# A change to a kernel

A Trainium2 kernel in Tile. Each change is traced through the code before it is run; then its result is given, and at the end why.

## The inputs

From the reference program:

~~~python
D_MODEL = 1024
BATCH = 1
SEQ = 256
DEPTH = 1
HEAD_DIM = 64
N_HEADS = D_MODEL // HEAD_DIM
N_HEADS_SB = N_HEADS // 2
N_HEADS_DIL = N_HEADS - N_HEADS_SB
D_SB = N_HEADS_SB * HEAD_DIM
D_DIL = N_HEADS_DIL * HEAD_DIM
DIL_PATTERNS = ((128, 1), (512, 4), (2048, 16))
BLOCK = 128
N_BUCKETS = 32
MAX_DISTANCE = 2048
N_EXPERTS = 16
N_GROUPS = 4
EXPERTS_PER_GROUP = N_EXPERTS // N_GROUPS
TOP_K = 2
D_FF_EXPERT = 1024
ALPHA = (2.0 * DEPTH) ** 0.25
BETA = (8.0 * DEPTH) ** -0.25
LN_EPS = 1e-5
NEG_INF = -1e30
kernel_name = "hymba_style_sb_dilated_grouped_moe_deepnorm"
_drawn_inputs = setup_inputs
def setup_inputs(seed: int = 0) -> dict:
    key = jax.random.key(seed)
    ks = jax.random.split(key, 20)
    f32 = jnp.float32
    d = D_MODEL
    s_in = d ** -0.5
    nrm = lambda k, shape: jax.random.normal(k, shape, f32)
    x = nrm(ks[0], (BATCH, SEQ, d))
    def qkv_cols(k, width):
        kq, kk, kv = jax.random.split(k, 3)
        return [nrm(kq, (DEPTH, d, width)) * s_in,
                nrm(kk, (DEPTH, d, width)) * s_in,
                nrm(kv, (DEPTH, d, width)) * (s_in * BETA)]
    w_in = jnp.concatenate(qkv_cols(ks[1], D_SB) + qkv_cols(ks[2], D_DIL), axis=-1)
    g_sb = 1.0 + 0.05 * nrm(ks[3], (DEPTH, D_SB))
    g_dil = 1.0 + 0.05 * nrm(ks[4], (DEPTH, D_DIL))
    w_out = nrm(ks[5], (DEPTH, d, d)) * (s_in * BETA)
    ln1_g = 1.0 + 0.05 * nrm(ks[6], (DEPTH, d))
    ln1_b = 0.02 * nrm(ks[7], (DEPTH, d))
    ln2_g = 1.0 + 0.05 * nrm(ks[8], (DEPTH, d))
    ln2_b = 0.02 * nrm(ks[9], (DEPTH, d))
    rel_bias = 0.5 * nrm(ks[10], (N_BUCKETS, N_HEADS_DIL))
    w_router = nrm(ks[11], (d, N_EXPERTS)) * s_in
    b_router = 0.01 * nrm(ks[12], (N_EXPERTS,))
    w_gate = nrm(ks[13], (DEPTH, N_EXPERTS, d, D_FF_EXPERT)) * s_in
    w_up = nrm(ks[14], (DEPTH, N_EXPERTS, d, D_FF_EXPERT)) * (s_in * BETA)
    w_down = nrm(ks[15], (DEPTH, N_EXPERTS, D_FF_EXPERT, d)) * (D_FF_EXPERT ** -0.5 * BETA)
    return {"x": x, "w_in": w_in, "g_sb": g_sb, "g_dil": g_dil, "w_out": w_out,
            "ln1_g": ln1_g, "ln1_b": ln1_b, "ln2_g": ln2_g, "ln2_b": ln2_b,
            "rel_bias": rel_bias, "w_router": w_router, "b_router": b_router,
            "w_gate": w_gate, "w_up": w_up, "w_down": w_down}
def setup_inputs(seed=0):
    import zlib
    import numpy as np
    out = dict(_drawn_inputs(seed))
    spreads = {}
    factors = {'ln2_b': 2.858, 'b_router': 6.426, 'g_sb': 2.72}
    for name, (base, spread) in spreads.items():
        noise = np.random.default_rng([zlib.crc32(name.encode()), seed]).standard_normal(out[name].shape)
        drawn = base * np.exp(spread * noise) if base else spread * noise
        out[name] = __import__('jax').numpy.asarray(drawn.astype(out[name].dtype))
    for name, factor in factors.items():
        out[name] = (out[name] * factor).astype(out[name].dtype)
    return out
~~~

## The kernel

This version passes the check below.

~~~python
import math
from collections import defaultdict
from contextlib import ExitStack
from functools import partial
import numpy as np
import concourse.bass as bass
import concourse.tile as tile
from concourse import bacc, bass_utils, mybir
from concourse.bass import ds
from concourse._compat import with_exitstack
F32 = mybir.dt.float32
I32 = mybir.dt.int32
AF = mybir.ActivationFunctionType
ALU = mybir.AluOpType
AX = mybir.AxisListType
D = 1024
T = 256
NT = T // 128
DH = 64
HG = 8
NP = HG // 2
NB = 32
MAX_DIST = 2048
PATTERNS = ((128, 1), (512, 4), (2048, 16))
E = 16
GRP = 4
EPG = E // GRP
FF = 1024
CAP = 64
ALPHA = 2.0 ** 0.25
LN_EPS = 1e-5
RMS_EPS = 1e-6
NEG = -1e30
C_ID, C_IOTA, C_EPS, C_N = 0, 128, 192, 194
R_EL, R_GW, R_LT, R_N = 0, 64, 80, 208
A_BD, A_MASK, A_REL, A_N = 0, 128, 512, 896
def constants():
    i = np.arange(128)
    c = np.zeros((128, C_N), np.float32)
    c[:, C_ID:C_ID + 128] = np.eye(128)
    c[:, C_IOTA:C_IOTA + CAP] = np.arange(1, CAP + 1)[None, :]
    c[:, C_EPS] = RMS_EPS
    c[:, C_EPS + 1] = LN_EPS
    r = np.zeros((128, R_N), np.float32)
    e = np.arange(EPG)
    r[:, R_EL:R_EL + 64] = np.tile((e[None, :] < e[:, None]).reshape(-1), GRP)[None, :]
    r[:, R_GW:R_GW + E] = np.repeat(np.arange(GRP, 0, -1), EPG)[None, :]
    r[:, R_LT:R_LT + 128] = i[:, None] < i[None, :]
    a = np.zeros((128, A_N), np.float32)
    a[:, A_BD:A_BD + 128] = (i[:, None] // DH == i[None, :] // DH) / DH
    strict = np.where(i[None, :] < i[:, None], 0.0, NEG)
    a[:, A_MASK:A_MASK + 384] = np.concatenate([strict, np.zeros((128, 128)), strict], 1)
    rel = a[:, A_REL:]
    d = 255 - np.arange(384)
    dp = np.maximum(d, 0)
    exact = NB // 2
    large = exact + (np.log(np.maximum(dp, 1).astype(np.float32) / np.float32(exact))
                     / np.float32(math.log(MAX_DIST / exact)) * (NB - exact)).astype(np.int32)
    bucket = np.where(dp < exact, dp, np.minimum(large, NB - 1))
    rel[bucket, np.arange(384)] = 1.0
    n = sum(((d >= 0) & (d <= w) & (d % r_ == 0)).astype(np.int32) for w, r_ in PATTERNS)
    rel[NB] = np.where(n > 0, np.log(np.maximum(n, 1).astype(np.float64)), NEG)
    return c, r, a
EARLY = 18
LATE = 3
ONCE = 2
W_IN, W_OUT = 12, 4
ALONE, PAIRED = 2, 96
FIRST = 8
LATER = 40
CUT = 128
PIECES = ((4, 4, 4, 4, 4), (4, 4, 4, 4, 2))
LAG = 3
BANKS = {"mm": 3, "z": 2, "tr": 1, "om": 2}
SPARE = 6
@with_exitstack
def trunk(ctx: ExitStack, tc: tile.TileContext, x, w_in, g_sb, g_dil, w_out, ln1_g, ln1_b, ln2_g, ln2_b,
          rel_bias, w_router, b_router, w_gate, w_up, w_down, cst_d, rou_d, att_d, out):
    nc = tc.nc
    x, out = x[0], out[0]
    w_in, w_out = w_in[0], w_out[0]
    w_exp = [w_gate[0], w_up[0], w_down[0]]
    def pool(stack, name, bufs=1, **kw):
        return stack.enter_context(tc.tile_pool(name=name, bufs=bufs, reuse_waits="tile", **kw))
    base = pool(ctx, "base")
    dram = pool(ctx, "dram", space=bass.MemoryType.DRAM)
    ps = pool(ctx, "ps", space=bass.MemoryType.PSUM)
    def bank(name):
        return ps.tile([128, 512], F32, name=name, bufs=BANKS[name])
    def follow(i, after, reason):
        tc.add_manual_dep(i.ins, after.ins.name, mybir.DependencyInfo(mybir.DependencyClass.NoSync,
                                                                      mybir.DependencyReason.DATA), reason=reason)
    late = []
    def slot(i):
        p = base if i < EARLY or i == EARLY + LATE else late[0]
        return p.tile([128, 2, D], F32, name=f"s{i}")
    OT, YS = EARLY + LATE, EARLY + LATE + 1
    def load_win(i, col, parts=(4, 4), between={}):
        src = w_in[:, col:col + 512].rearrange("(j p) f -> p j f", j=8)
        halves = [slot(2 * i + h).rearrange("p a b -> p (a b)").rearrange("p (j f) -> p j f", j=4) for h in range(2)]
        j = 0
        for n in parts:
            if j in between:
                between[j]()
            nc.sync.dma_start(halves[j // 4][:, j % 4:j % 4 + n], src[:, j:j + n])
            j += n
        return lambda j: halves[j // 4][:, j % 4]
    def warm(p, a, n, after=None):
        for i in range(n):
            i = nc.tensor.matmul(p[:, 0:128], a, a, start=True, stop=True)
            if after:
                follow(i, after, "in the wait that comes next")
    xs = base.tile([128, NT, D], F32, name="xs")
    cst = base.tile([128, C_N], F32, name="cst")
    def load_x(t, c):
        nc.sync.dma_start(xs[:, t, c * 512:(c + 1) * 512], x[t * 128:(t + 1) * 128, c * 512:(c + 1) * 512])
    load_x(0, 0)
    nc.scalar.dma_start(cst, cst_d)
    nc.scalar.preload_act_table_set("natural_log_exp_and_others")
    c_vs = load_win(0, 1024, (1, 1, 2, 2, 2), {2: lambda: load_x(0, 1)})
    load_x(1, 0)
    load_x(1, 1)
    ident = cst[:, C_ID:C_ID + 128]
    iota = cst[:, C_IOTA:C_IOTA + CAP]
    eps_rms = cst[:, C_EPS:C_EPS + 1]
    eps_ln = cst[:, C_EPS + 1:C_EPS + 2]
    ln_col = base.tile([128, 2, 8], F32, name="ln_col")
    ln1 = base.tile([128, 2, D], F32, name="ln1")
    pos1 = base.tile([128, NT, E], F32, name="pos1")
    gate = base.tile([128, NT, E], F32, name="gate")
    gate_ov = base.tile([128, NT, E], F32, name="gate_ov")
    cnt_i = base.tile([128, E], I32, name="cnt_i")
    most_i = base.tile([128, 1], I32, name="most_i")
    def picked(pair, t):
        pick = late[0].tile([128, 2, CAP], F32, name=f"pick{t}", bufs=1)
        i = nc.vector.tensor_tensor(pick, iota[:, None, :].to_broadcast([128, 2, CAP]),
                                    pos1[:, t, 2 * pair:2 * pair + 2][:, :, None].to_broadcast([128, 2, CAP]),
                                    op=ALU.is_equal)
        if pair:
            follow(i, turned[-1], "the pair before has been gathered")
        return pick.rearrange("p a b -> p (a b)")
    def gather(xp, t):
        pick = picked(0, t)
        for j in range(8):
            nc.tensor.matmul(xp[j // 4][:, j % 4 * 128:(j % 4 + 1) * 128], xs[:, t, j::8], pick,
                             start=t == 0 and j % 4 == 0, stop=t == NT - 1 and j % 4 == 3, skip_group_check=True)
    def turned_back(dst, src, j):
        return nc.vector.tensor_scalar(dst, src, ln_col[:, 0, j:j + 1], ln_col[:, 1, j:j + 1],
                                       op0=ALU.mult, op1=ALU.add)
    turned = []
    def by_model():
        return late[0].tile([128, 8, 128], F32, name="xg", bufs=1)
    def gathered(xp):
        xg = by_model()
        for j in range(8):
            turned.append(turned_back(xg[:, j], xp[j // 4][:, j % 4 * 128:(j % 4 + 1) * 128], j))
        return xg
    seq = [(e, m, j) for e in range(E) for m in range(3) for j in range(8)]
    starts = [*range(0, ALONE, 2), *range(ALONE + 1, PAIRED, 2), *range(PAIRED, len(seq), 2)]
    todo = [seq[n:n + 1 if n == PAIRED - 1 else n + 2] for n in starts]
    todo[-16:] = todo[-12:-4] + [[(e, 2, 2 * q)] for q in range(4) for e in (E - 2, E - 1)]
    order, rest = [], []
    ring = {}
    def source(e, m):
        return w_exp[m][e].rearrange("(p j) f -> p j f", j=8)
    def load_columns(s, e, q):
        s = s.rearrange("p a b -> p (a b)").rearrange("p (j f) -> p j f", j=8)
        src = source(e, 2)[:, :, q * 256:(q + 1) * 256]
        def part(s, src, lo, hi, n):
            for j in range(0, 8, n):
                nc.sync.dma_start(s[:, j:j + n, lo:hi], src[:, j:j + n, lo:hi])
        split = 256 - CUT if q == 3 else 256
        part(s, src, 0, split, PIECES[e - E][q])
        if e == E - 2:
            rest.append((s, src))
        elif split < 256:
            part(*rest[-1], split, 256, PIECES[0][4])
            part(s, src, split, 256, PIECES[1][4])
        return s
    def load(g, i, s=None):
        s = slot(i) if s is None else s
        e, m, j = g[0]
        if e >= E - 2 and m == 2:
            ring[e, j // 2] = load_columns(s, e, j // 2)
            return
        if len(g) == 2 and g[1] == (e, m, j + 1):
            nc.sync.dma_start(s, source(e, m)[:, j:j + 2])
        else:
            for a, (e, m, j) in enumerate(g):
                nc.sync.dma_start(s[:, a], source(e, m)[:, j])
        for a, row in enumerate(g):
            ring[row] = s[:, a], i if a == len(g) - 1 else None
    def load_next(i):
        if todo:
            load(todo.pop(0), i)
        else:
            order.append(i)
    def taken(row, refill=True):
        i = ring.pop(row)[1]
        if refill and i is not None and i < EARLY + LATE:
            load_next(i)
        return i
    def widened(p, row, xg, i):
        w = ring[row][0].rearrange("p (q c r) -> p c q r", c=2, r=4)
        j = row[2]
        for c in range(2):
            nc.tensor.matmul(p[c * CAP:(c + 1) * CAP], xg[:, j, i * CAP:(i + 1) * CAP], w[:, c],
                             start=j == 0, stop=j == 7)
    def ln_rows(dst, g, b):
        for i, v in enumerate((g, b)):
            nc.scalar.dma_start(dst[0:1, i], v)
            nc.gpsimd.partition_broadcast(dst[:, i], dst[0:1, i])
    with ExitStack() as mix:
        p_o = pool(mix, "p_o", side="right")
        oT = slot(OT).rearrange("p a b -> p (a b)").rearrange("p (n t) -> p n t", n=2 * NP)
        rou = p_o.tile([128, R_N], F32, name="rou")
        wr = p_o.tile([128, 8, E], F32, name="wr")
        br = p_o.tile([128, E], F32, name="br")
        g_row = p_o.tile([3 * HG, 128], F32, name="g_row")
        gT = p_o.tile([128, 3 * HG], F32, name="gT")
        ones = p_o.tile([128, 128], F32, name="ones")
        nc.vector.memset(ones, 1.0)
        warm(bank("tr"), ones, 6)
        with ExitStack() as att:
            sb = pool(att, "p_x", side="right")
            wk = pool(att, "att", 2)
            xT = sb.tile([128, 8, T], F32, name="xT")
            ac = wk.tile([128, A_N], F32, name="ac", bufs=1)
            nc.sync.dma_start(ac, att_d)
            nc.sync.dma_start(g_row[0:4], g_sb.rearrange("o (t p) -> (o t) p", p=128))
            nc.sync.dma_start(g_row[4:8], g_dil.rearrange("o (t p) -> (o t) p", p=128))
            nc.sync.dma_start(g_row[8:16], ln1_g.rearrange("o (t p) -> (o t) p", p=128))
            nc.sync.dma_start(g_row[16:24], ln1_b.rearrange("o (t p) -> (o t) p", p=128))
            rb = wk.tile([128, HG], F32, name="rb", bufs=1)
            nc.gpsimd.memset(rb, 0.0)
            nc.gpsimd.memset(rb[32:33], 1.0)
            nc.sync.dma_start(rb[0:NB], rel_bias)
            c_qs, c_ks = [load_win(i, c) for i, c in ((1, 0), (2, 512))]
            nc.sync.dma_start(wr, w_router.rearrange("(j p) e -> p j e", p=128))
            nc.sync.dma_start(br, bass.AP(tensor=b_router.tensor, offset=b_router.offset, ap=[[0, 128], [1, E]]))
            nc.sync.dma_start(ln_col[:, 0], ln1_g.rearrange("o (p j) -> (o p) j", j=8))
            nc.sync.dma_start(ln_col[:, 1], ln1_b.rearrange("o (p j) -> (o p) j", j=8))
            nc.sync.dma_start(rou, rou_d)
            ln_rows(ln1, ln1_g, ln1_b)
            nc.vector.tensor_scalar(ln1[:, 1], ln1[:, 1], ALPHA, None, op0=ALU.mult)
            c_vd, c_qd, c_kd = [load_win(i, c) for i, c in ((3, 2560), (4, 1536), (5, 2048))]
            wo = []
            for k in range(W_OUT):
                s = slot(W_IN + k)
                nc.sync.dma_start(s, w_out[k * 256:(k + 1) * 256].rearrange("(k p) d -> p k d", p=128))
                wo.append(s)
            def turn_x(t, j4):
                p = bank("mm")
                for j in range(4):
                    d = (j4 * 4 + j) * 128
                    i = nc.tensor.transpose(p[:, j * 128:(j + 1) * 128], xs[:, t, d:d + 128], ident)
                if t == j4 == 0:
                    warm(bank("tr"), ones, 3, i)
                dst = xT[:, j4 * 4:j4 * 4 + 4, t * 128:(t + 1) * 128]
                nc.any.tensor_copy(dst, p.rearrange("p (j k) -> p j k", j=4))
            turns = {(0, 0): (0, 0), (0, 2): (0, 1), (0, 7): (1, 0), (1, 2): (1, 1)}
            def values(w):
                v = sb.tile([128, NT, 512], F32, name="vv", bufs=2)
                for t in range(NT):
                    p = bank("mm")
                    for j in range(8):
                        if w is c_vs and (t, j) in turns:
                            turn_x(*turns[t, j])
                        nc.tensor.matmul(p, xT[:, j, t * 128:(t + 1) * 128], w(j), start=j == 0, stop=j == 7)
                    nc.any.tensor_copy(v[:, t], p)
                return v
            def keyed(w, i, name, scale, back=False):
                p = bank("mm")
                for j in range(8):
                    nc.tensor.matmul(p[:, 0:T], w(j)[:, i * 128:(i + 1) * 128], xT[:, j], start=j == 0, stop=j == 7)
                r = wk.tile([128, T], F32, name=name)
                if scale:
                    src = p[:, 0:T].rearrange("p (t q) -> p t q", t=NT)
                    nc.scalar.activation(r.rearrange("p (t q) -> p t q", t=NT), src[:, :, ::-1] if back else src,
                                         AF.Copy, scale=DH ** -0.5)
                else:
                    nc.vector.tensor_copy(r, p[:, 0:T])
                return r
            def logits(q, k):
                zs = [bank("z")[:, 0:384] for hh in range(2)]
                for lo, hi, kn in ((0, 128, 128), (128, 384, 256)):
                    for hh in range(2):
                        r = slice(hh * DH, (hh + 1) * DH)
                        t = lo // 128
                        nc.tensor.matmul(zs[hh][:, lo:hi], q[r, t * 128:(t + 1) * 128], k[r, 0:kn],
                                         start=True, stop=True)
                return zs
            def transposed(a, back=False):
                p = bank("tr")[:, 0:384]
                for b in range(3):
                    nc.tensor.transpose(p[:, b * 128:(b + 1) * 128], a[:, b * 128:(b + 1) * 128], ident)
                r = wk.tile([128, 384], F32, name="aT")
                src = p.rearrange("p (b q) -> p b q", b=3)
                nc.any.tensor_copy(r.rearrange("p (b q) -> p b q", b=3), src[:, :, ::-1] if back else src)
                return r
            def stick(z):
                zm = wk.tile([128, 384], F32, name="zm")
                nc.vector.tensor_tensor(zm, z, ac[:, A_MASK:A_MASK + 384], op=ALU.add)
                l = wk.tile([128, 384], F32, name="l")
                nc.vector.scalar_tensor_tensor(l, zm, -1.0, zm, op0=ALU.mult, op1=ALU.min)
                nc.scalar.activation(l, l, AF.Exp)
                nc.scalar.activation(l, l, AF.Ln, bias=1.0)
                nc.vector.scalar_tensor_tensor(l, zm, 0.0, l, op0=ALU.max, op1=ALU.add)
                s = wk.tile([128, 384], F32, name="s")
                for lo, hi in ((0, 128), (128, 384)):
                    nc.vector.tensor_tensor_scan(s[:, lo:hi][:, ::-1], l[:, lo:hi][:, ::-1],
                                                 zero.to_broadcast([128, hi - lo]), 0.0, op0=ALU.add, op1=ALU.add)
                nc.vector.tensor_tensor(s, zm, s, op=ALU.subtract)
                nc.scalar.activation(s, s, AF.Exp)
                return transposed(s)
            vec_d = dram.tile([HG, 384], F32, name="vec_d")
            def bias_vector():
                pvec = bank("mm")
                nc.tensor.matmul(pvec[0:HG, 0:384], rb, ac[:, A_REL:A_REL + 384], start=True, stop=True)
                vec = wk.tile([HG, 384], F32, name="vec", bufs=1)
                nc.scalar.copy(vec, pvec[0:HG, 0:384])
                nc.gpsimd.dma_start(vec_d, vec)
                pg = bank("mm")
                nc.tensor.transpose(pg[:, 0:3 * HG], g_row, ident[0:3 * HG, 0:3 * HG])
                nc.vector.tensor_copy(gT, pg[:, 0:3 * HG])
            def bias(h):
                f = wk.tile([128, 256], F32, name="f")
                nc.gpsimd.dma_start(f, bass.AP(tensor=vec_d.tensor, offset=vec_d.offset + h * 384,
                                               ap=[[1, 128], [1, 256]]))
                return f
            def dilated(z, f):
                st = wk.tile([128, 6], F32, name="st")
                l = wk.tile([128, 384], F32, name="l")
                s = wk.tile([128, 384], F32, name="s")
                spans = ((0, 128), (128, 384))
                for t, (lo, hi) in enumerate(spans):
                    nc.vector.tensor_tensor_reduce(l[:, lo:hi], z[:, lo:hi], f[:, 256 - (hi - lo):], 1.0, -3e38,
                                                   ALU.add, ALU.max, st[:, t:t + 1])
                nc.vector.tensor_scalar(st[:, 0:2], st[:, 0:2], -1.0, None, op0=ALU.mult)
                for t, (lo, hi) in enumerate(spans):
                    nc.scalar.activation(s[:, lo:hi], l[:, lo:hi], AF.Exp, bias=st[:, t:t + 1],
                                         accum_out=st[:, 2 + t:3 + t])
                nc.vector.reciprocal(st[:, 4:6], st[:, 2:4])
                for t, (lo, hi) in enumerate(spans):
                    nc.vector.tensor_scalar(s[:, lo:hi], s[:, lo:hi], st[:, 4 + t:5 + t], None, op0=ALU.mult)
                return transposed(s, True)
            zero = wk.tile([128, 1], F32, name="zero", bufs=1)
            nc.gpsimd.memset(zero, 0.0)
            def group(w_q, w_k, w_v, dil):
                v = values(w_v)
                for i in range(NP):
                    if not dil and i == 0:
                        bias_vector()
                    q = keyed(w_q, i, "q", True, dil)
                    k = keyed(w_k, i, "k", False)
                    fs = [bias(2 * i + hh) for hh in range(2)] if dil else None
                    zs = logits(q, k)
                    o = bank("om")
                    for hh in range(2):
                        h = 2 * i + hh
                        a = dilated(zs[hh], fs[hh]) if dil else stick(zs[hh])
                        c = slice(h * DH, (h + 1) * DH)
                        r = slice(hh * DH, (hh + 1) * DH)
                        nc.tensor.matmul(o[r, 0:T], v[:, 0, c], a[:, 0:256], start=True, stop=False)
                        nc.tensor.matmul(o[r, 128:T], v[:, 1, c], a[:, 256:384], start=False, stop=True)
                    sq = wk.tile([128, T], F32, name="sq", bufs=1)
                    nc.scalar.activation(sq, o[:, 0:T], AF.Square)
                    m = bank("om")
                    nc.tensor.matmul(m[:, 0:T], ac[:, A_BD:A_BD + 128], sq, start=True, stop=True)
                    rs = wk.tile([128, T], F32, name="rs", bufs=1)
                    nc.scalar.activation(rs, m[:, 0:T], AF.Ln, bias=eps_rms)
                    nc.scalar.activation(rs, rs, AF.Exp, scale=-0.5)
                    n = i + (NP if dil else 0)
                    nc.vector.scalar_tensor_tensor(oT[:, n], o[:, 0:T], gT[:, n:n + 1], rs, op0=ALU.mult, op1=ALU.mult)
            group(c_qs, c_ks, c_vs, False)
            group(c_qd, c_kd, c_vd, True)
        late.append(pool(ctx, "late"))
        first = [todo.pop(FIRST) for _ in range(ONCE)]
        for i in range(W_IN + W_OUT, EARLY):
            load_next(i)
        for i in range(W_IN):
            load_next(i)
        load(first[0], YS)
        for i in range(LATE):
            load_next(EARLY + i)
        wk = pool(mix, "post", 2, side="right")
        load(seq[ALONE:ALONE + 1], None, wk.tile([128, 1, D], F32, name="one", bufs=1))
        wg = wk.tile([128, 8, E], F32, name="wg", bufs=1)
        sums = wk.tile([128, 2, E], F32, name="sums", bufs=1)
        for i, w in enumerate((wg, wr)):
            nc.vector.tensor_tensor(w, wr, gT[:, HG * (i + 1):HG * (i + 2)][:, :, None].to_broadcast([128, 8, E]),
                                    op=ALU.mult)
            nc.vector.tensor_reduce(sums[:, i], w.rearrange("p j e -> p e j"), axis=AX.X, op=ALU.add)
        lp = bank("om")
        nc.tensor.matmul(lp[:, 0:2 * E], ones, sums.rearrange("p a e -> p (a e)"), start=True, stop=True)
        nc.vector.tensor_copy(sums[:, 0], lp[:, 0:E])
        nc.vector.tensor_tensor(sums[:, 1], br, lp[:, E:2 * E], op=ALU.add)
        parts = [[(0, 512), (512, 1024)], [(0, 512), (512, 896), (896, 1024)]]
        pr = [[bank("z" if lo > 512 * (1 - t) else "mm") for lo, hi in parts[t]] for t in range(NT)]
        def project(t, n, ks):
            lo, hi = parts[t][n]
            for k in ks:
                nc.tensor.matmul(pr[t][n][:, 0:hi - lo], oT[:, k, t * 128:(t + 1) * 128],
                                 wo[k // 2][:, k % 2, lo:hi], start=k == 0, stop=k == 7)
        def small(name, *shape):
            return wk.tile([128, *shape], F32, name=name)
        for t in range(NT):
            for n in range(len(parts[t])):
                project(t, n, range(0, 4))
        for i in range(W_OUT // 2):
            load_next(W_IN + i)
        hots = small("hot", NT, E)
        for t in range(NT):
            st = wk.tile([128, 3, 6], F32, name="bst")
            mv = wk.tile([128, 4], F32, name="mv")
            nT = by_model()
            lp = bank("om")
            def land(n):
                s = xs[:, t, slice(*parts[t][n])]
                nc.vector.scalar_tensor_tensor(s, s, ALPHA, pr[t][n][:, 0:parts[t][n][1] - parts[t][n][0]],
                                               op0=ALU.mult, op1=ALU.add)
                nc.vector.bn_stats(st[:, n], s)
            def turn(n, p):
                lo, hi = parts[t][n]
                for j in range(lo, hi, 128):
                    nc.tensor.transpose(p[:, j - lo:j - lo + 128], xs[:, t, j:j + 128], ident)
                nc.scalar.copy(nT[:, lo // 128:hi // 128], p[:, 0:hi - lo].rearrange("p (j c) -> p j c", c=128))
            def route(n):
                for j in range(parts[t][n][0] // 128, parts[t][n][1] // 128):
                    nc.tensor.matmul(lp[:, 0:E], nT[:, j], wg[:, j], start=j == 0, stop=j == 7)
            last = len(parts[t]) - 1
            for n in range(last):
                project(t, n, range(4, 8))
            land(0)
            turn(0, bank("tr"))
            project(t, last, range(4, 8))
            for n in range(1, last + 1):
                land(n)
                turn(n, bank("z" if n < last else "tr"))
            for n in range(last + 1):
                route(n)
            if t == NT - 1:
                load(first[1], OT)
                for i in range(W_OUT // 2, W_OUT):
                    load_next(W_IN + i)
            nc.vector.bn_aggr(mv[:, 0:2], st[:, 0:len(parts[t])].rearrange("p a b -> p (a b)"))
            rs = mv[:, 2:3]
            nc.scalar.activation(rs, mv[:, 1:2], AF.Ln, bias=eps_ln)
            nc.scalar.activation(rs, rs, AF.Exp, scale=-0.5)
            nc.vector.scalar_tensor_tensor(mv[:, 3:4], mv[:, 0:1], -1.0, rs, op0=ALU.mult, op1=ALU.mult)
            z = small("lg", E)
            p = small("p", E)
            st = small("rst", 5)
            nc.vector.scalar_tensor_tensor(z, sums[:, 0], mv[:, 3:4], sums[:, 1], op0=ALU.mult, op1=ALU.add)
            nc.vector.scalar_tensor_tensor(z, lp[:, 0:E], rs, z, op0=ALU.mult, op1=ALU.add)
            nc.vector.tensor_reduce(st[:, 0:1], z, axis=AX.X, op=ALU.max, negate=True)
            last_exp = nc.scalar.activation(p, z, AF.Exp, bias=st[:, 0:1])
            nc.scalar.activation(xs[:, t], xs[:, t], AF.Identity, scale=rs, bias=mv[:, 3:4])
            pe = p.rearrange("p (g e) -> p g e", g=GRP)
            ze = z.rearrange("p (g e) -> p g e", g=GRP)
            other = ze[:, :, None, :].to_broadcast([128, GRP, EPG, EPG])
            own = ze[:, :, :, None].to_broadcast([128, GRP, EPG, EPG])
            cmp = small("cmp", E, 2, EPG)
            ties = cmp[:, :, 1].rearrange("p (g a) b -> p g a b", g=GRP)
            before = rou[:, R_EL:R_EL + 64].rearrange("p (g a b) -> p g a b", g=GRP, a=EPG)
            nc.vector.tensor_tensor(ties, other, own, op=ALU.is_equal)
            nc.vector.tensor_tensor(cmp[:, :, 0].rearrange("p (g a) b -> p g a b", g=GRP), other, own, op=ALU.is_gt)
            nc.vector.tensor_tensor(ties, ties, before, op=ALU.mult)
            rank = small("rank", GRP, EPG)
            nc.vector.tensor_reduce(rank.rearrange("p g e -> p (g e)"), cmp.rearrange("p e a b -> p e (a b)"),
                                    axis=AX.X, op=ALU.add)
            top = small("top", GRP, EPG)
            nc.vector.scalar_tensor_tensor(top, rank, 1.5, pe, op0=ALU.is_lt, op1=ALU.mult)
            two = small("two", E)
            nc.vector.tensor_scalar(two, rank.rearrange("p g e -> p (g e)"), 1.5, None, op0=ALU.is_lt)
            gs = small("gs", 2, GRP)
            nc.vector.tensor_reduce(gs[:, 0], top, axis=AX.X, op=ALU.add)
            nc.vector.tensor_reduce(st[:, 1:2], gs[:, 0], axis=AX.X, op=ALU.max)
            nc.vector.scalar_tensor_tensor(gs[:, 1], gs[:, 0], st[:, 1:2], rou[:, R_GW:R_GW + E:EPG],
                                           op0=ALU.is_ge, op1=ALU.mult)
            nc.vector.tensor_reduce(st[:, 2:3], gs[:, 1], axis=AX.X, op=ALU.max)
            hot = hots[:, t]
            nc.vector.scalar_tensor_tensor(hot, rou[:, R_GW:R_GW + E], st[:, 2:3], two,
                                           op0=ALU.is_equal, op1=ALU.mult)
            pp = bank("om")
            for b in range(t):
                nc.tensor.matmul(pp[:, 0:E], ones, hots[:, b], start=b == 0, stop=False)
            nc.tensor.matmul(pp[:, 0:E], rou[:, R_LT:R_LT + 128], hot, start=t == 0, stop=True)
            nc.vector.scalar_tensor_tensor(pos1[:, t], pp[:, 0:E], 1.0, hot, op0=ALU.add, op1=ALU.mult)
            if t == 0:
                xp = [bank("mm") for j4 in range(2)]
            if t:
                gather(xp, t)
            with tc.high_priority(offset=-LATER):
                if not t:
                    gather(xp, t)
                nc.vector.scalar_tensor_tensor(gate[:, t], p, 1.0, hot, op0=ALU.mult, op1=ALU.mult,
                                               accum_out=st[:, 3:4])
                nc.vector.reciprocal(st[:, 4:5], st[:, 3:4])
                nc.vector.tensor_scalar(gate[:, t], gate[:, t], st[:, 4:5], None, op0=ALU.mult)
                nc.vector.scalar_tensor_tensor(gate_ov[:, t], pos1[:, t], CAP + 0.5, gate[:, t],
                                               op0=ALU.is_gt, op1=ALU.mult)
        xg = gathered(xp)
        with tc.high_priority(offset=-LATER):
            pp = bank("om")
            for t in range(NT):
                nc.tensor.matmul(pp[:, 0:E], ones, hots[:, t], start=t == 0, stop=t == NT - 1)
            nc.vector.tensor_copy(cnt_i, pp[:, 0:E])
            mostf = small("mostf", 1)
            nc.vector.tensor_reduce(mostf, pp[:, 0:E], axis=AX.X, op=ALU.max)
            nc.vector.tensor_copy(most_i, mostf)
            warm(bank("z"), ident, 5)
        gate0 = bank("mm")
        for row in seq[:ALONE + 1]:
            widened(gate0, row, xg, 0)
            taken(row)
    wk = pool(ctx, "exp", side="right")
    def table(name, after):
        follow(nc.scalar.preload_act_table_set(name), after, "one function set after another")
    table("silu_and_others", last_exp)
    most = nc.values_load(most_i[0:1, 0:1], min_val=0, max_val=T)
    held, fin = [], []
    acc = ys2 = last_silu = None
    toks = [slice(t * 128, (t + 1) * 128) for t in range(NT)]
    def quarters(v, c):
        return v.rearrange("p (h c f) -> p c h f", h=2, c=2)[:, c]
    def both(p):
        return p.rearrange("p (h f) -> p h f", h=2)
    class Gather:
        def __init__(self, pair):
            self.pair = pair
            self.pick = [None] * NT
            self.xp = [None, None]
            self.xt = [None, None]
            self.xg = None
        def rows(self, c, t):
            if self.pick[t] is None:
                self.pick[t] = picked(self.pair, t)
            if not t:
                self.xp[c] = bank("z")
            nc.tensor.matmul(self.xp[c], self.pick[t], xs[:, t, c * 512:(c + 1) * 512], start=t == 0, stop=t == NT - 1)
            if t == NT - 1:
                nc.scalar.copy(ys2[:, 1, c * 512:(c + 1) * 512], self.xp[c])
        def turn(self, h):
            if not h:
                self.xg = by_model()
            p = bank("z")
            for j in range(4 * h, 4 * h + 4):
                nc.tensor.transpose(p[:, j % 4 * 128:(j % 4 + 1) * 128], ys2[:, 1, j::8], ident)
            for j in range(4 * h, 4 * h + 4):
                turned.append(turned_back(self.xg[:, j], p[:, j % 4 * 128:(j % 4 + 1) * 128], j))
    backs = {}
    def put_back(pair):
        p = bank("z")
        for t in range(NT):
            wp = wk.tile([128, 2, CAP], F32, name=f"wp{t}", bufs=1)
            for i in range(2):
                e = 2 * pair + i
                nc.vector.tensor_scalar(wp[:, i], iota, pos1[:, t, e:e + 1], gate[:, t, e:e + 1],
                                        op0=ALU.is_equal, op1=ALU.mult)
            nc.tensor.transpose(p[:, t * 128:(t + 1) * 128], wp.rearrange("p a b -> p (a b)"), ident)
        backs[pair] = wk.tile([128, T], F32, name="back", bufs=1)
        nc.any.tensor_copy(backs[pair], p[:, 0:T])
    def spread(pair, t, c):
        p = bank("om")
        nc.tensor.matmul(p, backs[pair][:, toks[t]], ys2[:, 0, c * 512:(c + 1) * 512], start=True, stop=True)
        a = acc[:, t, c * 512:(c + 1) * 512]
        nc.vector.tensor_tensor(a, a, p, op=ALU.add)
    def residual():
        nonlocal acc
        acc = slot(OT)
        for t in range(NT):
            nc.vector.scalar_tensor_tensor(acc[:, t], xs[:, t], ALPHA, ln1[:, 0], op0=ALU.mult, op1=ALU.mult)
            nc.gpsimd.tensor_tensor(acc[:, t], acc[:, t], ln1[:, 1], op=ALU.add)
    def settle(t, c):
        if not c:
            fin.append([bank(("om", "z")[t]) for _ in range(2)])
        nc.tensor.matmul(both(fin[t][c]), ident, quarters(acc[:, t], c), start=True, stop=False,
                         skip_group_check=True)
    def expert(e, xg, others):
        nonlocal last_silu, ys2
        i = e % 2
        def other(*place):
            for f in others.pop(place, ()):
                f()
        gu = []
        for m in range(2):
            p = gate0 if e == m == 0 else bank("mm")
            for j in range(ALONE + 1 if e == m == 0 else 0, 8):
                other("gu"[m], j)
                widened(p, (e, m, j), xg, i)
                hold = e == SPARE and m == 0 and j < 6
                s = taken((e, m, j), not hold)
                if hold and s is not None:
                    held.append(s)
            gu.append(p)
        h = wk.tile([128, 512], F32, name="h", bufs=1)
        last_silu = nc.scalar.activation(h, gu[0], AF.Silu)
        other("t", 0)
        p = bank("mm")
        hT = wk.tile([128, 4, 2, CAP], F32, name="hT", bufs=2)
        for rs in (range(0, 2), range(2, 4)):
            a, b = (v.rearrange("p (q r) -> p q r", r=4)[:, :, rs[0]:rs[0] + 2] for v in (h, gu[1]))
            nc.vector.tensor_tensor(a, a, b, op=ALU.mult)
            for r in rs:
                nc.tensor.transpose(p[:, r * 128:(r + 1) * 128], h[:, r::4], ident)
            nc.scalar.copy(hT[:, rs[0]:rs[0] + 2].rearrange("p r c s -> p (r c s)"),
                           p[:, rs[0] * 128:rs[0] * 128 + 256])
        if e < E - 2:
            y = bank("tr")
            for j in range(8):
                other("d", j)
                w = ring[e, 2, j][0]
                for c in range(2):
                    nc.tensor.matmul(y[c * CAP:(c + 1) * CAP], hT[:, j % 4, j // 4], w[:, c * 512:(c + 1) * 512],
                                     start=j == 0, stop=j == 7)
                taken((e, 2, j))
            if e == 0:
                ys2 = slot(YS)
                residual()
            for c in range(2):
                nc.any.tensor_copy(ys2[i * CAP:(i + 1) * CAP, 0, c * 512:(c + 1) * 512], y[c * CAP:(c + 1) * CAP])
        assert not others, others
        return hT
    def pairs(first, end):
        nonlocal xg
        for pair in range(first, end):
            a, b = defaultdict(list), defaultdict(list)
            if pair > first:
                for n, (t, c) in enumerate((t, c) for t in range(NT) for c in range(2)):
                    a["g", 2 + n].append(partial(spread, pair - 1, t, c))
            a["u", 2].append(partial(put_back, pair))
            if pair < E // 2 - 1:
                nxt = Gather(pair + 1)
                if pair:
                    a["t", 0].append(partial(nxt.rows, 0, 0))
                else:
                    b["g", 4].append(partial(nxt.rows, 0, 0))
                b["u", 0].append(partial(nxt.rows, 0, 1))
                b["u", 4].append(partial(nxt.rows, 1, 0))
                b["t", 0].append(partial(nxt.rows, 1, 1))
                b["d", 3].append(partial(nxt.turn, 0))
                b["d", 4].append(partial(nxt.turn, 1))
            else:
                a["t", 0].append(partial(settle, 0, 0))
                b["g", 4].append(partial(settle, 0, 1))
                b["u", 0].append(partial(settle, 1, 0))
                b["t", 0].append(partial(settle, 1, 1))
            hTs = [expert(2 * pair + i, xg, o) for i, o in enumerate((a, b))]
            if pair < E // 2 - 1:
                xg = nxt.xg
        if end < E // 2:
            for t in range(NT):
                for c in range(2):
                    spread(end - 1, t, c)
        return hTs
    with tc.manual_schedule(engines={mybir.EngineType.PE}):
        pairs(0, SPARE // 2 + 1)
    overflow(tc, most, held, slot, bank, xs, ident, turned_back, cnt_i, gate_ov, w_exp, acc)
    for i in held:
        load_next(i)
    with tc.manual_schedule(engines={mybir.EngineType.PE}):
        hTs = pairs(SPARE // 2 + 1, E // 2)
    back = backs[E // 2 - 1]
    ln2, last = slot(order.pop(0)), slot(order.pop(0))
    ln_rows(ln2, ln2_g, ln2_b)
    table("natural_log_exp_and_others", last_silu)
    edges = [0, 256, 512, 768, D - CUT, D]
    chunks = list(zip(edges, edges[1:]))
    st = [wk.tile([128, len(chunks), 6], F32, name="bst", bufs=2) for t in range(NT)]
    def land(n, after):
        lo, hi = chunks[n]
        for t in range(NT):
            p = fin[t][lo // 256 % 2][:, lo // 512 * 256 + lo % 256:][:, 0:hi - lo]
            i = nc.tensor.matmul(p, back[:, toks[t]], last[:, 0, lo:hi], start=False, stop=True,
                                 skip_group_check=True)
            follow(i, after, "the rows are on their way meanwhile")
            nc.vector.bn_stats(st[t][:, n], p)
        return i
    for n, (lo, hi) in enumerate(chunks):
        y = bank("mm")[:, 0:hi - lo]
        for step in range(8 + LAG):
            for c, j in ((0, step), (1, step - LAG)):
                if not 0 <= j < 8:
                    continue
                w = ring[E - 2 + c, lo // 256][:, j, lo % 256:][:, 0:hi - lo]
                i = nc.tensor.matmul(y[c * CAP:(c + 1) * CAP], hTs[c][:, j % 4, j // 4], w, start=j == 0, stop=j == 7)
                if n and step == LAG and c == 0:
                    follow(i, landed, "the rows before land first")
            if n and step == LAG - 1:
                landed = land(n - 1, i)
        nc.scalar.copy(last[:, 0, lo:hi], y)
    land(len(chunks) - 1, i)
    mvs = [wk.tile([128, 4], F32, name="mv", bufs=2) for t in range(NT)]
    for mv, s in zip(mvs, st):
        stats = nc.vector.bn_aggr(mv[:, 0:2], s.rearrange("p a b -> p (a b)"))
        nc.scalar.activation(mv[:, 2:3], mv[:, 1:2], AF.Ln, bias=eps_ln)
        nc.scalar.activation(mv[:, 2:3], mv[:, 2:3], AF.Exp, scale=-0.5)
        nc.vector.scalar_tensor_tensor(mv[:, 3:4], mv[:, 0:1], -1.0, mv[:, 2:3], op0=ALU.mult, op1=ALU.mult)
    for t, c in ((0, 0), (1, 1), (0, 1), (1, 0)):
        s, g, b, o = (quarters(v, c) for v in (acc[:, t], ln2[:, 0], ln2[:, 1], out[toks[t]]))
        f = both(fin[t][c])
        mv = mvs[t]
        if t == c == 1:
            nc.scalar.activation(s, f, AF.Identity, scale=mv[:, 2:3], bias=mv[:, 3:4])
        for h in ((slice(0, 1), slice(1, 2)) if t else (slice(0, 2),)):
            if t == c == 1:
                nc.gpsimd.tensor_tensor(s[:, h], s[:, h], g[:, h], op=ALU.mult)
                nc.gpsimd.tensor_tensor(s[:, h], s[:, h], b[:, h], op=ALU.add)
            else:
                i = nc.vector.scalar_tensor_tensor(s[:, h], f[:, h], mv[:, 0:1], g[:, h],
                                                   op0=ALU.subtract, op1=ALU.mult)
                if t == c == 0:
                    follow(i, stats, "all deviations first")
                nc.vector.scalar_tensor_tensor(s[:, h], s[:, h], mv[:, 2:3], b[:, h], op0=ALU.mult, op1=ALU.add)
            (nc.scalar if t == c == 1 else nc.sync).dma_start(o[:, h], s[:, h])
def overflow(tc, most, slots, slot, bank, xs, ident, turned_back, cnt_i, gate_ov, w_exp, acc):
    nc = tc.nc
    with tc.If(most > CAP):
        xo = slot(slots[0]).rearrange("p a b -> p (a b)").rearrange("p (j t) -> p j t", j=8)
        wgu = slot(slots[1]).rearrange("p a b -> p (a b)").rearrange("p (m j f) -> p m j f", m=2, j=8)
        wd = slot(slots[2])
        for t in range(NT):
            for j in range(8):
                p = bank("z")
                nc.tensor.transpose(p[:, 0:128], xs[:, t, j::8], ident)
                turned_back(xo[:, j, t * 128:(t + 1) * 128], p[:, 0:128], j)
        with tc.For_i(0, E) as e:
            n = nc.values_load(cnt_i[0:1, ds(e, 1)], min_val=0, max_val=T)
            with tc.If(n > CAP):
                py = [[bank("om") for c in range(2)], [bank("tr"), bank("z")]]
                for f in range(8):
                    for m in range(2):
                        src = w_exp[m][ds(e, 1)].rearrange("o (p j) f -> p (o j) f", j=8)
                        nc.gpsimd.dma_start(wgu[:, m], src[:, :, f * 128:(f + 1) * 128])
                    src = w_exp[2][ds(e, 1)].rearrange("o (k p) f -> p (o k) f", p=128)
                    nc.gpsimd.dma_start(wd[:, 0], src[:, f])
                    pgu = []
                    for m in range(2):
                        p = bank("mm")[:, 0:T]
                        for j in range(8):
                            nc.tensor.matmul(p, wgu[:, m, j], xo[:, j], start=j == 0, stop=j == 7)
                        pgu.append(p)
                    hT = wd[:, 1, 0:T]
                    nc.scalar.activation(hT, pgu[0], AF.Silu)
                    nc.vector.tensor_tensor(hT, hT, pgu[1], op=ALU.mult)
                    for t in range(NT):
                        for c in range(2):
                            nc.tensor.matmul(py[t][c], hT[:, t * 128:(t + 1) * 128], wd[:, 0, c * 512:(c + 1) * 512],
                                             start=f == 0, stop=f == 7)
                for t in range(NT):
                    for c in range(2):
                        a = acc[:, t, c * 512:(c + 1) * 512]
                        nc.vector.scalar_tensor_tensor(a, py[t][c], gate_ov[:, t, ds(e, 1)], a,
                                                       op0=ALU.mult, op1=ALU.add)
_INS = ["x", "w_in", "g_sb", "g_dil", "w_out", "ln1_g", "ln1_b", "ln2_g", "ln2_b", "rel_bias", "w_router",
        "b_router", "w_gate", "w_up", "w_down"]
def kernel(**inputs):
    nc = bacc.Bacc("TRN2", target_bir_lowering=False, num_devices=1, dynamic_dma_scratch_size=4096)
    arrays, args = {}, []
    data = [(n, np.ascontiguousarray(inputs[n])) for n in _INS] + list(zip(("cst", "rou", "att"), constants()))
    for name, a in data:
        arrays[f"in_{name}_dram"] = a
        args.append(nc.dram_tensor(f"in_{name}_dram", a.shape, mybir.dt.from_np(a.dtype), kind="ExternalInput").ap())
    args.append(nc.dram_tensor("out_0_dram", (1, T, D), F32, kind="ExternalOutput").ap())
    with tile.TileContext(nc) as tc:
        trunk(tc, *args)
    r = bass_utils.run_bass_kernel_spmd(nc, [arrays], core_ids=[0])
    return r.results[0]["out_0_dram"]
~~~

## The check

Each version is built for the chip and then run in the instruction-level simulator with its race detector on. The run must end, and the outputs must be finite and agree with the reference within bounds. A version can fail by a data race, a semaphore race, a deadlock, NaN or inf, wrong values, a read of memory that it has not written, or a refusal by the build. The simulator fills memory that was never written with NaN and refuses most reads of bytes that still belong to an earlier tile. Tile gives a tile its slot at its first write; tiles of one tag take their slots in the order in which the code first writes them, while other ready work may be reordered; a deadlock over slots is found when the kernel is built. The race detector takes semaphore waits and drains, with what follows from them, as order. Queue order serves between TensorE's matmuls and transposes, except in the row-tile case below; on another engine it does not order a compute instruction's write after an earlier compute instruction's read, whatever the distance. It also counts as data races, when nothing orders them, two engines on one PSUM bank and 32-partition quadrant, reads included; two matmuls from different row tiles of one tiling mode into one bank and quadrant; and two Pool instructions in which different Q7 cores both read or both write the same 16 partitions, the cores being counted from each operand's start partition. A wait on an engine's compute instruction covers its earlier compute instructions. Most reads of SBUF or PSUM bytes last written under another tensor's name are refused, padding included.

## Change 1, to the kernel above

~~~diff
--- before.py
+++ after.py
@@ -622,11 +622,15 @@
                 nc.any.tensor_copy(ys2[i * CAP:(i + 1) * CAP, 0, c * 512:(c + 1) * 512], y[c * CAP:(c + 1) * CAP])
         assert not others, others
         return hT
-    def pairs(first, end):
+    def general():
+        overflow(tc, most, held, slot, bank, xs, ident, turned_back, cnt_i, gate_ov, w_exp, acc)
+        for i in held:
+            load_next(i)
+    def pairs():
         nonlocal xg
-        for pair in range(first, end):
+        for pair in range(E // 2):
             a, b = defaultdict(list), defaultdict(list)
-            if pair > first:
+            if pair:
                 for n, (t, c) in enumerate((t, c) for t in range(NT) for c in range(2)):
                     a["g", 2 + n].append(partial(spread, pair - 1, t, c))
             a["u", 2].append(partial(put_back, pair))
@@ -646,21 +650,14 @@
                 b["g", 4].append(partial(settle, 0, 1))
                 b["u", 0].append(partial(settle, 1, 0))
                 b["t", 0].append(partial(settle, 1, 1))
+            if pair == SPARE // 2:
+                b["g", 6].append(general)
             hTs = [expert(2 * pair + i, xg, o) for i, o in enumerate((a, b))]
             if pair < E // 2 - 1:
                 xg = nxt.xg
-        if end < E // 2:
-            for t in range(NT):
-                for c in range(2):
-                    spread(end - 1, t, c)
         return hTs
     with tc.manual_schedule(engines={mybir.EngineType.PE}):
-        pairs(0, SPARE // 2 + 1)
-    overflow(tc, most, held, slot, bank, xs, ident, turned_back, cnt_i, gate_ov, w_exp, acc)
-    for i in held:
-        load_next(i)
-    with tc.manual_schedule(engines={mybir.EngineType.PE}):
-        hTs = pairs(SPARE // 2 + 1, E // 2)
+        hTs = pairs()
     back = backs[E // 2 - 1]
     ln2, last = slot(order.pop(0)), slot(order.pop(0))
     ln_rows(ln2, ln2_g, ln2_b)
@@ -716,7 +713,7 @@
             (nc.scalar if t == c == 1 else nc.sync).dma_start(o[:, h], s[:, h])
 def overflow(tc, most, slots, slot, bank, xs, ident, turned_back, cnt_i, gate_ov, w_exp, acc):
     nc = tc.nc
-    with tc.If(most > CAP):
+    with tc.If(most > CAP, preferred_fallthrough_block=False):
         xo = slot(slots[0]).rearrange("p a b -> p (a b)").rearrange("p (j t) -> p j t", j=8)
         wgu = slot(slots[1]).rearrange("p a b -> p (a b)").rearrange("p (m j f) -> p m j f", m=2, j=8)
         wd = slot(slots[2])
~~~

### Trace

1. The diff, hunk by hunk.
 - `general()` wraps the `overflow` call and the refill of `held`; it touches the three held slots, `todo` and `ring`.
 - `pairs()` loses its bounds and runs pairs 0 to 7; `if pair:` replaces `if pair > first:`.
 - `b["g", 6].append(general)` for pair 3 puts the general path into expert 7, before its gate row 6.
 - The tail of four `spread(end - 1, t, c)` calls goes, and one `manual_schedule` on PE covers everything.
 - `tc.If` gains `preferred_fallthrough_block=False`.

2. Names first. `general` reads `tc, most, held, slot, bank, xs, ident, turned_back, cnt_i, gate_ov, w_exp, acc`. All are locals of `trunk`, bound before `pairs()` is called. `acc` starts as None and is set by `residual()` during expert 0, so at expert 7 the closure finds the tile. `other` does `others.pop(place, ())` and calls `f()`; `general` takes no argument. `b["g", 6]` is met, since expert 7 runs `range(0, 8)` with the key "g". The final assertion therefore sees an empty dictionary.

3. Are three slots in `held` by then? Expert 6 is i = 0 of pair 3. With `e == SPARE and m == 0 and j < 6`, rows (6,0,0) to (6,0,5) start at sequence index 144. After `PAIRED` = 96 the groups start at even indices, so these rows are three whole pairs, each giving a slot number at its second row. `slots[0]`, `slots[1]` and `slots[2]` exist. Their last PE readers precede the If in traced PE order.

4. Do the rows still reach `ring` in time? In the former order expert 7 ran to its end with the three slots idle. Now they are refilled at gate row 6 of expert 7, so rows enter `ring` no later than before. `todo` is popped from the front, so the order of rows is unchanged; only the slot carrying each row changes. All these slots have the shape `[128, 2, D]`. At the end, `order` gets a slot whenever `todo` is empty, and far more than two rows are consumed after that. `order.pop(0)` twice has something to take.

5. Could the refill be an SP load that waits on later work? Loads traced before the If wait only for rows consumed before gate row 6 of expert 7. The held refills wait for the If's users of the same slots, `xo`, `wgu` and `wd`, or for the expert-6 readers when it is not taken. Neither waits for anything behind itself. No cycle here.

6. Bank tag "mm", three buffers. At the insertion, expert 7's gate tile `p` is open: rows 0 to 5 have accumulated, rows 6 and 7 are to come. Expert 6's gate, up and transpose tiles were read by its SiLU, products and copies, which do not depend on anything behind the If. Inside, each f takes two "mm" tiles: `p = bank("mm")[:, 0:T]` for m = 0 and 1. Live at f = 0: 1 + 2 = 3. At f = 1 the two earlier ones are released by the SiLU and the product, so again 3; f = 7 likewise. The limit is met exactly. This needs a released slot to be reusable while the older gate tile remains live; Tile allocates slots from a free pool, so it does not need the oldest one back.

7. Bank tag "z", two buffers. For pair 3, `a["t", 0]` runs `nxt.rows(0, 0)` in expert 6, which opens `xp[0]` with `start=t == 0`. It closes at `b["u", 0]`, after gate row 6 of expert 7. So one "z" tile is open across the If. The sixteen transposes into `bank("z")` run through the other slot one by one, each released by `turned_back`. Then `py[1][1]` takes that slot: 1 + 1 = 2. It closes within the count.

8. Tags "om" (two) and "tr" (one). Expert 6's spreads at "g" 2 to 5 are finished with by vector adds, and its `y` is copied to `ys2` at its end. Expert 7 takes its own `y` only at "d". `py` can have both "om" tiles and the one "tr" tile. `settle` opens `fin` only in pair 7.

9. Can the overflow matmuls damage the two open groups? The Trainium skill's PSUM page says a first matmul clears the bits of its bank and written quadrants only. `py`, `pgu` and the transposes occupy other banks than gate `p` and `xp[0]`, by the counts above. Rows 6 and 7 then add to rows 0 to 5, and `rows(0, 1)` adds to `rows(0, 0)`. The same engine writes before and after the branch, and no other engine touches either bank before the group closes. Values hold on the taken and untaken paths.

10. The removed tail: who adds pair 3 now? In pair 4, `if pair:` is true and `a["g", 2 + n]` appends the four spreads of pair 3. They run at gate rows 2 to 5 of expert 8. `backs[3]` is written in expert 6 at ("u", 2), and its single slot is claimed again only by `put_back(4)` at ("u", 2) of expert 8, after the spreads. `ys2[:, 0]` is overwritten at expert 8's end, also after. Pair 7's contribution is not spread; it is added in `land`, as before. No pair is missed or doubled.

11. Does the overflow sum survive the new order? `overflow` adds `gate_ov * py` into `acc`, and pair 3's spread adds later. Each is an add by VectorE to the same tile with tracked dependences, so only rounding order changes. Positions above `CAP` match no `iota` entry, so the sets stay disjoint.

12. Other state live at the If includes `xg` of pair 3, `pick0` of pair 4, `backs[3]`, and half of `ys2[:, 0]`. The If body writes only the held slots, PSUM banks and `acc`. `pick1` is first written at `b["u", 0]`. None is overwritten.

13. Does an If with a `For_i` inside belong in `manual_schedule` on PE? Its definition is not printed, nor is the keyword `preferred_fallthrough_block`. An If is scheduled as a discrete unit, which fits a fixed PE order: rows before, the unit, rows after. The keyword names block layout and changes no operand. No printed line contradicts either use; this remains the chief uncertainty.

14. Weighing: the riskiest new access is the open gate bank and open `xp[0]` across the branch. "mm" closes at 1 + 2 of 3 and "z" at 1 + 1 of 2, and no later matmul starts in those banks before the groups end. Row order, slots and spreads close too. The forecast is a pass, with the residual risk in control flow under the manual schedule: a build refusal or a slot deadlock.

Verdict before the run: it passes the check (chance of passing: 70 in 100).

### Result

The version deadlocked.

~~~text
DeadlockException: Deadlock detected!
Tile wp0_2681 (needed by I-2682, InstTensorScalarPtr from kernel.py::559) is waiting for a slot of tag 'wp0' (without tag= or offset=, a tile's tag is its name) of pool 'exp' (bufs=1); all of that tag's slots are held by wp0_2449.
Tile wp1_2685 (needed by I-2686, InstTensorScalarPtr from kernel.py::559) is waiting for a slot of tag 'wp1' (without tag= or offset=, a tile's tag is its name) of pool 'exp' (bufs=1); all of that tag's slots are held by wp1_2453.
Tile z_2002 (needed by I-1998, BassTileConditionalBlock from kernel.py::716) is waiting for a slot of tag 'z' (without tag= or offset=, a tile's tag is its name) of pool 'ps' (bufs=2); only 1 of that tag's slots is held (by z_1940), but this control-flow block can't start until as many are free as its body uses.
Tile s17_2311 (needed by I-2312, InstDMACopy from kernel.py::187) is waiting for a slot of tag 's17' (without tag= or offset=, a tile's tag is its name) of pool 'base' (bufs=1); all of that tag's slots are held by s17_1801.
Tile s0_2322 (needed by I-2323, InstDMACopy from kernel.py::187) is waiting for a slot of tag 's0' (without tag= or offset=, a tile's tag is its name) of pool 'base' (bufs=1); all of that tag's slots are held by s0_1807.
Tile s1_2328 (needed by I-2329, InstDMACopy from kernel.py::187) is waiting for a slot of tag 's1' (without tag= or offset=, a tile's tag is its name) of pool 'base' (bufs=1); all of that tag's slots are held by s1_1828.
Tile s2_2336 (needed by I-2337, InstDMACopy from kernel.py::187) is waiting for a slot of tag 's2' (without tag= or offset=, a tile's tag is its name) of pool 'base' (bufs=1); all of that tag's slots are held by s2_1844.
Tile s3_2342 (needed by I-2343, InstDMACopy from kernel.py::187) is waiting for a slot of tag 's3' (without tag= or offset=, a tile's tag is its name) of pool 'base' (bufs=1); all of that tag's slots are held by s3_1859.
[cut]
~~~

## Trying a fix

`z_2002`, needed by the `tc.If` block `I-1998`, waits while `z_1940` holds one of the two "z" slots. The block starts only with as many "z" slots free as its body uses, so here both. `z_1940` is likely `xp[0]` of `nxt`: pair 3 opens it at `a["t", 0]` in expert 6 and closes it at `b["u", 0]` in expert 7. PE's fixed order puts that close behind the block, which `b["g", 6].append(general)` placed in between. The block and the close wait for each other; the `wp0`, `wp1` and `s` lines are likely consequences, and the message is cut. The expert's own gate bank is open there too. A repair must enter the block with no bank open: between expert 7 and expert 8 neither group is, and no gather needs moving.

~~~diff
--- before.py
+++ after.py
@@ -651,7 +651,7 @@
                 b["u", 0].append(partial(settle, 1, 0))
                 b["t", 0].append(partial(settle, 1, 1))
+            hTs = [expert(2 * pair + i, xg, o) for i, o in enumerate((a, b))]
             if pair == SPARE // 2:
-                b["g", 6].append(general)
-            hTs = [expert(2 * pair + i, xg, o) for i, o in enumerate((a, b))]
+                general()
             if pair < E // 2 - 1:
                 xg = nxt.xg
~~~

After expert 7 both gathers, both turns, the gate and up banks and `y` have all their readers traced, so every "z", "mm", "om" and "tr" slot can come free before the block. Pair 3's spreads still follow in expert 8, with `backs[3]` and `ys2` intact, and `general` still runs inside the one loop. Held slots are refilled where they were before the change. The remaining risk is a branch and a loop under the manual PE order, possibly hidden by the deadlock. Chance of passing: 83 in 100.

The patched version passed the check.

The run confirms that the cycle is gone and that a branch with a loop inside one `manual_schedule` passes; the patched version was not run on a chip. The patch cures the fault for the check. It keeps the single `pairs()` loop, pair 3's spreads in expert 8 and the `tc.If` keyword, and gives up entering the block inside expert 7. Whether "mm" alone would have blocked there is untested, so the words "must enter the block with no bank open" ask for more than the message shows: it asks only that as many slots of a tag are free as the body uses, and it reports "z" alone among the bank tags in the lines printed.

## Why change 1 failed

The deciding rule comes from the message: a control-flow block starts only when as many slots of a tag are free as its body uses for tiles not yet live. Tag "z" has two buffers. The body asks for sixteen in `p = bank("z")` and one more in `py`, and with one slot free it could not start, so it uses both. In the printed code `xp[0]` is the one "z" tile whose last use comes after the block in the PE order, which fits `z_1940`.

Before the change, `overflow` stood between two `pairs` calls. By then `b["d", 3]` and `b["d", 4]` had turned each gather, and the tail spreads had been traced, so no bank waited for a PE instruction behind the `If`.

On a chip. The build stops while the instructions are being ordered, so no program exists and nothing reaches a chip.

The trace in hindsight. Step 7 rightly saw "So one "z" tile is open across the If", but went wrong at "1 + 1 = 2. It closes within the count." It counted tiles live at each moment inside the body, as if the sixteen transposes could share the one remaining slot. Nothing established that; the block needs its slots free before it starts.

Step 6 uses the same count for "mm", "The limit is met exactly", and is unsupported for the same reason; no run tests it alone, since the patched version enters the block with the gate tile closed as well. Step 5's "No cycle here" speaks of loads only; the cycle ran through the PE order, which was not checked against a block's slots. Step 14 repeats the false count, ""z" at 1 + 1 of 2", though it does name a slot deadlock as the residual risk.

Step 13 wrote that an `If` is scheduled as a discrete unit but did not apply this to slots. Its chief uncertainty, the branch under the manual PE order, was not the fault: the patched version keeps both that and the keyword, and passes.

The printed code gave a warning: `"z": 2`, seventeen `bank("z")` requests in the body, and `rows(0, 0)` and `rows(0, 1)` on opposite sides of `general`.

To carry over. When a conditional block is moved into a fixed PE order, list every tile whose release needs an instruction that the order keeps behind the block, and compare the slots left free per tag with what the whole body uses for tiles not yet live, which must be free before it starts, rather than counting tile by tile inside it.
